# A change to a kernel

A Trainium2 kernel in raw Bass. Each change is traced through the code before it is run; then its result is given, and at the end why.

## The inputs

From the reference program:

~~~python
D_MODEL = 1024
BATCH = 1
SEQ = 512
DEPTH = 1
HEAD_DIM = 64
MIX_WIDTH = D_MODEL
ATTN_WIDTH = MIX_WIDTH // 2
ATTN_Q_HEADS = ATTN_WIDTH // HEAD_DIM
ATTN_KV_HEADS = 2
KV_WIDTH = ATTN_KV_HEADS * HEAD_DIM
WINDOW = 128
ATTN_BLOCK = 128
RWKV_WIDTH = MIX_WIDTH // 4
RWKV_HEADS = RWKV_WIDTH // HEAD_DIM
DECAY_LORA = 64
ICLR_LORA = 64
RWKV_LN_EPS = 64e-5
GLA_VAL_WIDTH = MIX_WIDTH // 4
GLA_HEADS = 4
GLA_VAL_DIM = GLA_VAL_WIDTH // GLA_HEADS
GLA_KEY_WIDTH = GLA_VAL_WIDTH // 2
GLA_KEY_DIM = GLA_KEY_WIDTH // GLA_HEADS
GLA_GATE_LORA = 16
GLA_GATE_NORMALIZER = 16.0
GLA_CHUNK = 64
IN_SPLITS = (ATTN_WIDTH, KV_WIDTH, KV_WIDTH, ATTN_WIDTH,
             3 * RWKV_WIDTH, RWKV_WIDTH,
             GLA_KEY_WIDTH, GLA_KEY_WIDTH, GLA_VAL_WIDTH, GLA_VAL_WIDTH)
IN_WIDTH = 2 * ATTN_WIDTH + 2 * KV_WIDTH + 4 * RWKV_WIDTH + 2 * GLA_KEY_WIDTH + 2 * GLA_VAL_WIDTH
NORM_EPS = 1e-6
DEPTH_2 = 2
N_META = 16
BLOCK_Q = 128
ROPE_THETA = 10000.0
RMS_EPS = 1e-6
def setup_inputs(seed=0):
    out = dict(first_inputs(seed))
    for name, value in second_inputs(seed + 1).items():
        if name != "x":
            out[name + "_2"] = value
    return out
def setup_inputs(seed=0):
    import zlib
    import numpy as np
    out = dict(_drawn_inputs(seed))
    spreads = {}
    factors = {'attn_sinks': 4.357,
     'rwkv_mu_w': 8.0,
     'rwkv_a0': 4.001,
     'rwkv_k_k': 5.165,
     'rwkv_k_a': 2.887,
     'rwkv_ln_w': 3.394,
     'rwkv_ln_b': 4.687,
     'gla_gk_b': 3.448,
     'gla_norm_w': 3.373,
     'da_lambda_q1_2': 8.0,
     'da_subln_2': 3.265,
     'dsa_norm_2': 4.327,
     'dsa_idx_k_norm_2': 5.623,
     'ffn_norm_2': 2.877,
     'ffn_conv_b_2': 2.923}
    for name, (base, spread) in spreads.items():
        noise = np.random.default_rng([zlib.crc32(name.encode()), seed]).standard_normal(out[name].shape)
        drawn = base * np.exp(spread * noise) if base else spread * noise
        out[name] = __import__('jax').numpy.asarray(drawn.astype(out[name].dtype))
    for name, factor in factors.items():
        out[name] = (out[name] * factor).astype(out[name].dtype)
    return out
~~~

## The kernel

This version passes the check below. Parts that the changes do not touch are left out, as marked.

~~~python
import math
from contextlib import ExitStack
import numpy as np
from concourse import mybir
P = 128
D = 1024
KT = D // P
T1 = 512
META = 16
T2 = T1 + META
HALF = T2 // 2
KEEP = META - 4
# ... lines 13 to 19 left out
BIG = 1e30
# ... lines 21 to 33 left out
N_ADA = 16
N_GATE = 8
N_IN1 = 26
# ... lines 37 to 41 left out
S_IN1 = N_ADA
# ... lines 43 to 54 left out
def build(nc, ins, out_t):
# ... lines 56 to 62 left out
    def sb(name, shape, dt=F32):
        return ctx.enter_context(nc.sbuf_tensor(name, shape, dt))
    def sem(name):
        return ctx.enter_context(nc.semaphore(name))
    class Steps:
        def __init__(self, eng, counter):
            self.eng, self.counter, self.n = eng, counter, 0
        def did(self, ins):
            ins.then_inc(self.counter, 1)
            self.n += 1
            return ins
        def settle(self):
            self.eng.wait_ge(self.counter, self.n)
        def link(self, ins):
            self.did(ins)
            self.settle()
    psum = ctx.enter_context(nc.psum_tensor("banks", [P, 8, 512], F32))
    h = sb("h", [P, KT, T2])
    cols = sb("cols", [P, NCOL])
    ident = sb("ident", [P, P])
    ones = sb("ones", [P, P])
    identb = sb("identb", [P, P], BF16)
    causalb = sb("causalb", [P, P], BF16)
    eye16b = sb("eye16b", [P, P], BF16)
    rs = sb("rs", [P, T2])
    ada = sb("ada", [P, 24])
    small = sb("small", [P, 64])
# ... lines 90 to 94 left out
    causalf = sb("causalf", [P, P])
    F32R = mybir.dt.float32r
    first = ExitStack()
    ARENA = 31040
    arena = first.enter_context(nc.sbuf_tensor("arena", [P, ARENA], F32))
# ... lines 100 to 103 left out
    norm_tmp = first.enter_context(nc.sbuf_tensor("norm_tmp", [P, T2], F32))
    class Carve:
        def __init__(self, base, size):
            self.base, self.size, self.at = base, size, 0
        def take(self, *dims):
            n = int(np.prod(dims))
            v = self.base[:, self.at:self.at + n]
            self.at += n
            assert self.at <= self.size, (self.at, self.size)
            names = "abcd"[:len(dims)]
            if len(dims) == 1:
                return v
            return v.rearrange("p (" + " ".join(names) + ") -> p " + " ".join(names), **dict(zip(names[:-1], dims[:-1])))
    def col(name, i=0, n=1):
        a = COL[name][0] + i
        return cols[:, a:a + n]
    c1 = Carve(arena, ARENA)
    bones = c1.take(P)
    agate = c1.take(4, T1)
    rgate = c1.take(2, T1)
    ggate = c1.take(2, T1)
    mix_at = c1.at
    mix = c1.take(8, T1)
# ... lines 127 to 130 left out
    zb = c1.take(6, T1 + 1)
    c1.take(10)
    sg = c1.take(2, T1)
    asig = c1.take(2, T1)
    front = c1.at
    gq = c1.take(T1)
    gk = c1.take(T1)
    gv = c1.take(2, T1)
    gz = c1.take(T1)
    low = c1.take(T1)
    glow = c1.take(T1)
    att_at = c1.at
# ... lines 143 to 148 left out
    tail_at = c1.at
    alibi = c1.take(8, 256)
    loraW = c1.take(KT, P)
    lora2 = c1.take(5, P)
    dmix = c1.take(T1)
    cond = c1.take(D)
    gate_w = c1.take(D)
# ... lines 156 to 195 stand in the diff
    ck = Carve(hn_raw, KT * (T2 + 1))
    r_t = ck.take(16, 64)
    r_wt = ck.take(16, 64)
    r_wtt = ck.take(16, 64)
    r_ub = ck.take(16, 64)
    r_u = r_t
    y1_buf = Carve(arena[:, front:ARENA], ARENA - front).take(KT, T1)
# ... lines 203 to 206 left out
    gblock = first.enter_context(nc.sbuf_tensor("gblock", [P, 256], F32))
    reset64 = first.enter_context(nc.sbuf_tensor("reset64", [P, T1], F32))
    reset128 = first.enter_context(nc.sbuf_tensor("reset128", [P, T1], F32))
    first.close()
    rounded = ExitStack()
    class Overlay:
        def __init__(self):
            self.at = 0
        def take(self, name, at, dims):
            if at > self.at:
                rounded.enter_context(nc.sbuf_tensor("ahead_of_" + name, [P, at - self.at], F32))
            self.at = at + int(np.prod(dims))
            return rounded.enter_context(nc.sbuf_tensor(name, [P, *dims], F32R))
# ... lines 220 to 250 left out
    cb.at = ARENA2 - 8 * 2 * T2 - 5 * 1024
# ... lines 252 to 272 left out
    heads_out.enter_context(nc.sbuf_tensor("ahead_of_o_lo", [P, 2 * T2], F32))
    o_lo = heads_out.enter_context(nc.sbuf_tensor("o_lo", [P, KT, T2], F32R))
    heads_out.enter_context(nc.sbuf_tensor("ahead_of_o_hi", [P, ARENA2 - 8 * 2 * T2 - 10 * T2], F32))
# ... lines 276 to 278 left out
    third.enter_context(nc.sbuf_tensor("tables_again", [P, 2 * T2], F32))
# ... lines 280 to 307 left out
    S = {n: sem(n) for n in names}
    block = ctx.enter_context(nc.Block())
    def bank(b, n=T1):
        return psum[:, b, 0:n]
# ... lines 312 to 319 left out
    ITEMS = 31
# ... lines 321 to 350 left out
    def items(v, i):
        return v[:, 8 * i:8 * i + 8]
    def eye64(n):
        return rmask[:, 256:320].rearrange("p (a m) -> p a m", a=1).to_broadcast([P, n, 64])
# ... lines 355 to 363 stand in the diff
        return v.rearrange("p (n a w) -> p n a w", a=2, w=1 << lv)[:, :, late, :]
    TILES = [(n, min(P, T2 - n * P)) for n in range(5)]
    EPS = 1e-6
    SELECTED = float(np.float32(-3e38))
# ... lines 368 to 417 left out
        earlier = n - S_SPLIT + 1
# ... lines 419 to 427 left out
    def tensor_block2(pe):
        mm = nc.tensor.matmul
# ... lines 430 to 435 left out
        def both(g, w, x, j, k, first, last, parts=ALL):
# ... lines 437 to 447 left out
        def project(s0, groups, v, free, after=None, parts=ALL, between=None):
# ... lines 449 to 771 left out
    def act_block2(act):
        A = nc.scalar.activation
        st = Steps(act, S["act_step"])
        st.n = 1
# ... lines 776 to 797 left out
        def scatter(i, p, dst):
            act.wait_ge(S["rope_done"], i + 1)
            for r in range(4):
                m = 4 * p + r
                for half, src in enumerate((rope_t(i, 0), rope_t(i, 3))):
                    at = 64 * (m % 2) + 32 * half
# ... lines 804 to 814 left out
        def da_attention():
            def exps(v):
# ... lines 817 to 820 left out
                for c in range(2):
                    if hd is None:
                        dst, src = halves(prob(v, c)), psum[:, 2 * c:2 * c + 2, 0:HALF]
                    else:
                        dst, src = prob(v, c)[:, 0:keys(n)], psum[:, 2 * (v % 2) + c, 0:keys(n)]
# ... lines 826 to 967 left out
    def vector_block2(ve, st):
        V = nc.vector
# ... lines 970 to 1046 left out
        def da_attention():
# ... lines 1048 to 1092 left out
            def scale(hd):
# ... lines 1094 to 1099 left out
            def low(j):
# ... lines 1101 to 1132 left out
        def dsa_attention():
            def soft(v):
# ... lines 1135 to 1138 left out
                if p is None:
                    V.tensor_tensor_reduce(out=halves(dsa_prob(v, 0)), in0=psum[:, 2 * (v % 2):2 * (v % 2) + 2, 0:HALF], in1=halves(sel[:, 3, :]),
                                           scale=-0.125, scalar=BIG, op0=ALU.add, op1=ALU.min, accum_out=stat[:, v % 4, 0:1]).then_inc(S["a_max"], 2)
# ... lines 1142 to 1155 left out
            def out(v):
                p, n = DSA_UNITS[v]
                src = psum[:, 6 + v % 2, 0:P]
# ... lines 1159 to 1274 left out
        st.link(V.scalar_tensor_tensor(out=halves(k_inv), in0=psum[:, 6:8, 0:HALF], scalar=1.0 / P, in1=halves(k_rs), op0=ALU.mult, op1=ALU.mult))
# ... lines 1276 to 1355 left out
    def _(sp):
# ... lines 1357 to 1395 left out
        def dsa_scatter(i):
            sp.wait_ge(S["rope_done"], i + 1)
            for r in range(4):
                m = 4 * ((i - 8) % 2 if i < 10 else (i - 10) % 4) + r
                dst = (qi_sb if i < 10 else qs if i < 14 else kz)[:, m // 2, :]
                for half, src in enumerate((rope_t(i, 0), rope_t(i, 3))):
                    at = 64 * (m % 2) + 32 * half
# ... lines 1403 to 1416 left out
    def _(pe):
        mm = nc.tensor.matmul
# ... lines 1419 to 1441 left out
        for q in range(4):
            for m in range(4 * q, 4 * q + 4):
                pe.wait_ge(w_loaded[m % RING], 16 * (m // RING + 1))
            for k in range(KT):
                r = slice(32 * (k % 4), 32 * (k % 4) + 32)
                at = 4 * (q % 2)
# ... lines 1448 to 1520 left out
        def s1_values(u):
# ... lines 1522 to 1526 left out
            if u >= 1:
                pe.wait_ge(S["s1_out"], u)
# ... lines 1529 to 1533 left out
            last.then_inc(S["s1_pv"], 1)
# ... lines 1535 to 1540 left out
        for g in range(12, N_IN1):
            def between(k, at=8 * (g - 12)):
                if at + k == 0:
                    s1_scores(0)
                if (at + k) % 7 == 6:
                    s1_step((at + k) // 7)
            in1(g + 5, g, between=between)
        s1_values(15)
        def column_sums(out, src):
            for n in range(4):
                last = mm(out[:, 2 * n:2 * n + 2], src[:, n * P:(n + 1) * P], bones[:, 0:P:64], start=True, stop=True)
            return last
        def spread_columns(out, src):
            for n in range(4):
                for s in range(2):
# ... lines 1556 to 1632 stand in the diff
            else:
                pe.wait_ge(S["r_masked"], 4 * k + 4)
            for m in (2 * TURNS[k], 2 * TURNS[k] + 1):
                at = 64 * (m % 8)
                for q, src in enumerate((r_zr[:, m, 0, :], r_z1[:, m, :], r_z2[:, m, :], zb[:, 4 + m // 8, 1 + at:65 + at])):
                    last = both_heads(lambda s: psum[64 * s:64 * s + 64, 4 * (k % 2) + 3, 256 * (m % 2) + 64 * q:256 * (m % 2) + 64 * q + 64],
                                      src, rmask[:, 256:320])
# ... lines 1640 to 1666 left out
        for lv in range(6):
# ... lines 1668 to 1729 left out
        for i in range(2):
            pe.wait_ge(S["r_ysb"], i + 1)
            mm(r_bank(i, 1), bones, sg[:, i, :], start=True, stop=True).then_inc(S["r_norm_pe"], 1)
        for i in range(2):
            pe.wait_ge(S["r_norm_act"], i + 1)
            column_sums(r_bank(i, 3), r_bon[:, i, :]).then_inc(S["r_norm_pe"], 1)
        for i in range(2):
            pe.wait_ge(S["r_norm_dve"], i + 5)
            spread_columns(r_bank(i, 0), r_cols[:, 16 + 8 * i:24 + 8 * i]).then_inc(S["r_norm_pe"], 1)
        for g in range(N_OUT):
            w = split_slot(S_OUT1 + g)
            for j, k in enumerate(MIX_ORDER):
                if g == 0:
                    pe.wait_ge(S["hn_ready"], 2 * KT + j + 1)
                last = three(bank(OUT_BANKS[g]), w, k, mix_hi(k), mix_lo(k), j == 0, j == KT - 1)
            last.then_inc(S["slot_used"], 1)
        pe.wait_ge(S["norm_sq"], KT + 3)
        norm_sums1(1)
        tensor_block2(pe)
    @block.gpsimd
# ... lines 1750 to 1759 stand in the diff
                    pool.wait_ge(S["r_masked"], 4 * i + 4)
                else:
                    pool.wait_ge(S["r_tps"], 2 * (lv - 2) + i + 1)
                    if lv == 2:
                        pool.wait_ge(S["x_upd"], i + 1)
                g.tensor_tensor(items(r_n[:, lv % 2], i), items(r_pr, i)[:, :, 0, :], lvlmask[:, lv:lv + 1, :].to_broadcast([P, 8, 64]),
# ... lines 1766 to 1768 left out
    def _(act):
        A = nc.scalar.activation
        st = Steps(act, S["act_step"])
# ... lines 1772 to 1774 left out
        for k in range(KT):
            if k % 4 == 0:
                act.wait_ge(S["x_in_2" if k else "x_in"], 16)
            A(hn1[:, k, 0:T1], h[:, k, META:T2], ACT.Square).then_inc(S["norm_sq"], 1)
        act.wait_ge(S["norm_var"], 1)
        A(rs[:, 0:T1], rs[:, 0:T1], ACT.Sqrt).then_inc(S["norm_std"], 1)
        for q in range(4):
            act.wait_ge(S["slot_used"], 4 * q + 4)
            A(ada_row[:, q, :], psum[:, 2 + q, :], ACT.Copy).then_inc(S["ada_copied"], 1)
        for k in range(KT):
            act.wait_ge(S["hn_ready"], k + 1)
            A(h1_hi(k), h1[:, k, 1:T1 + 1], ACT.Copy).then_inc(S["x_hi"], 1)
        weight_high(act, S_SPLIT)
        weight_high(act, S_SPLIT + 1)
        def take(item):
            if item < 8 and item != 0:
                act.wait_ge(S["slot_used"], S_IN1 + item + 1)
            elif item == 0:
                act.wait_ge(S["lora_done"], 1)
            elif item < 13:
                act.wait_ge(S["lora_done"], 2 + item - 8)
            else:
                act.wait_ge(S["slot_used"], S_IN1 + item - 5 + 1)
            return in_bank(item)
# ... lines 1799 to 1823 left out
        for j in range(2):
            take(10 + j)
            evac(asig[:, j, :], 10 + j, ACT.Sigmoid, bias=col("a0", j)).then_inc(done, 1)
        take(12)
        evac(gz, 12, ACT.Identity, bias=col("gk_b")).then_inc(done, 1)
        for j in range(4):
            ahead(8 + j)
            take(13 + j)
            evac(agate[:, j, :], 13 + j, ACT.Silu).then_inc(done, 1)
            if j == 0:
                act.wait_ge(S["g_absz"], 1)
                st.link(A(norm_tmp[:, 0:T1], norm_tmp[:, 0:T1], ACT.Exp))
                A(norm_tmp[:, 0:T1], norm_tmp[:, 0:T1], ACT.Ln, bias=1.0).then_inc(S["g_ln"], 1)
        act.wait_ge(S["v1_trans"], 1)
        A(v1tok, psum[:, 7, 0:512].rearrange("p (a b) -> p a b", a=4), ACT.Copy).then_inc(S["v1_tok"], 1)
        def s1_exp(u):
# ... lines 1840 to 1843 left out
            for s in range(2):
                A(p1[:, u % 2, s, 0:w], p1[:, u % 2, s, 0:w], ACT.Exp, bias=small[:, o + 2 + s:o + 3 + s],
                  accum_out=small[:, o + 4 + s:o + 5 + s])
            A(small[:, o + 6:o + 8], small[:, o + 6:o + 8], ACT.Exp).then_inc(S["s1_exp"], 1)
        def s1_copy(u):
# ... lines 1849 to 1851 left out
            if u >= 2:
                act.wait_ge(S["s1_pv"], u - 1)
            A(pt1[:, u % 2, 0:w], psum[:, 6, 0:w], ACT.Copy).then_inc(S["s1_pt"], 1)
        LATE = ([(zb[:, j, 1:T1 + 1], 1.0) for j in range(6)] + [(gq, 32.0 ** -0.5), (gk, 1.0)] + [(gv[:, j, :], 1.0) for j in range(2)]
                + [(rgate[:, j, :], 1.0) for j in range(2)] + [(ggate[:, j, :], 1.0) for j in range(2)])
        def late(j):
            dst, f = LATE[j]
# ... lines 1859 to 1864 stand in the diff
        s1_exp(0)
        for u in range(16):
            while 8 * taken + 7 <= 7 * u + 6 and taken < 14:
                late(taken)
                taken += 1
# ... lines 1870 to 1909 stand in the diff
            A(r_tok[:, m:m + 2, :, :], psum[:, 4 * (k % 2) + 3, :].rearrange("p (u q m) -> p u q m", u=2, q=4), ACT.Copy).then_inc(S["r_toksb"], 1)
        def r_copy(dst, i, b, **kw):
            return A(items(dst, i), r_bank(i, b).rearrange("p (u m) -> p u m", u=8), ACT.Copy, **kw)
        for lv in range(6):
# ... lines 1914 to 1922 left out
        for i in range(2):
            act.wait_ge(S["r_wps"], 2 + 2 * i + 2)
            r_copy(r_wt, i, 1, scale=-1.0).then_inc(S["r_wsb"], 1)
            act.wait_ge(S["r_ups"], i + 1)
            r_copy(r_ub, i, 3).then_inc(S["r_usb"], 1)
        def out_high(k):
            A(mix_hi(k), mix[:, k, :], ACT.Copy).then_inc(S["x_hi"], 1)
        for i in range(2):
            act.wait_ge(S["r_yps"], i + 1)
            A(sg[:, i, :], r_bank(i, 2), ACT.Copy).then_inc(S["r_ysb"], 1)
        act.wait_ge(S["s1_out"], 16)
        out_high(0)
        out_high(1)
        for i in range(2):
            act.wait_ge(S["r_norm_dve"], i + 1)
            A(r_bon[:, i, :], sg[:, i, :], ACT.Square).then_inc(S["r_norm_act"], 1)
        out_high(2)
        out_high(3)
        for i in range(2):
            act.wait_ge(S["r_norm_dve"], i + 3)
            A(r_cols[:, 16 + 8 * i:24 + 8 * i], r_cols[:, 16 + 8 * i:24 + 8 * i], ACT.Sqrt).then_inc(S["r_norm_act"], 1)
# ... lines 1944 to 1961 left out
    def _(ve):
        V = nc.vector
        st = Steps(ve, S["dve_step"])
# ... lines 1965 to 1978 left out
            st.link(V.tensor_tensor(ada[:, 4 * q:4 * q + 4], psum[:, (6, 7, 3, 2)[q], 0:4], col("ada_b", 4 * q, 4), ALU.add))
# ... lines 1980 to 2017 left out
        V.scalar_tensor_tensor(out=norm_tmp[:, 0:T1], in0=gz, scalar=-1.0, in1=gz, op0=ALU.mult, op1=ALU.min).then_inc(S["g_absz"], 1)
        weight_low(ve, S_IN1 + 8 + SPLIT)
        ve.wait_ge(S["g_ln"], 1)
        st.link(V.scalar_tensor_tensor(out=gz, in0=gz, scalar=0.0, in1=norm_tmp[:, 0:T1], op0=ALU.min, op1=ALU.subtract))
# ... lines 2022 to 2024 left out
        def s1_max(u):
# ... lines 2026 to 2039 left out
            V.tensor_scalar(small[:, o + 2:o + 4], small[:, o:o + 2], -1.0, None, ALU.mult).then_inc(S["s1_soft"], 1)
        def s1_normalise(u):
# ... lines 2042 to 2048 left out
            V.tensor_scalar(p1[:, u % 2, 1, 0:w], p1[:, u % 2, 1, 0:w], small[:, o + 5:o + 6], None, ALU.mult).then_inc(S["s1_prob"], 1)
        def s1_gate(u):
            n, g = divmod(u, 4)
            t = slice(n * P, (n + 1) * P)
            ve.wait_ge(S["s1_pv"], u + 1)
            V.tensor_tensor(mix[:, g, t], psum[:, 7, 0:P], agate[:, g, t], ALU.mult).then_inc(S["s1_out"], 1)
        s1_max(0)
        split = 0
        for u in range(16):
            s1_normalise(u)
            while 8 * split + 7 <= 7 * u + 6 and split < 14:
                weight_low(ve, S_IN1 + 12 + split + SPLIT)
                split += 1
            if u + 1 < 16:
                s1_max(u + 1)
            if u >= 1:
                s1_gate(u - 1)
            if 2 <= u < 8:
# ... lines 2067 to 2185 stand in the diff
            ve.wait_ge(S["r_tps"], i + 1)
            V.tensor_tensor(items(r_x, i)[:, :, 0, :], r_bank(i, 0).rearrange("p (u m) -> p u m", u=8), eye64(8), ALU.add).then_inc(S["x_upd"], 1)
        for lv in range(1, 5):
            for i in range(2):
                for b in range(2):
# ... lines 2191 to 2207 left out
        for i in range(2):
            ve.wait_ge(S["r_kps"], i + 1)
            V.tensor_tensor(r_s[:, 8 * i + 1:8 * i + 8], r_whole(i, 2, 7),
                            r_el[:, 8 * i:8 * i + 7].rearrange("p (u o) -> p u o", o=1).to_broadcast([P, 7, 64]), ALU.mult).then_inc(S["r_ssb"], 1)
# ... lines 2212 to 2220 left out
        def out_low(j):
            k = MIX_ORDER[j]
            ve.wait_ge(S["x_hi"], KT + j + 1)
            V.tensor_tensor(mix_lo(k), mix[:, k, :], mix_hi(k).bitcast(F32), ALU.subtract).then_inc(S["hn_ready"], 1)
        for i in range(2):
            ve.wait_ge(S["r_norm_pe"], i + 1)
            V.scalar_tensor_tensor(out=sg[:, i, :], in0=r_bank(i, 1), scalar=-1.0 / 64, in1=sg[:, i, :], op0=ALU.mult, op1=ALU.add).then_inc(S["r_norm_dve"], 1)
        out_low(0)
        out_low(1)
        for i in range(2):
            ve.wait_ge(S["r_norm_pe"], i + 3)
            V.tensor_scalar(r_cols[:, 16 + 8 * i:24 + 8 * i], r_bank(i, 3)[:, 0:8], 1.0 / 64, 64e-5, ALU.mult, ALU.add).then_inc(S["r_norm_dve"], 1)
        out_low(2)
        out_low(3)
        for i in range(2):
            ve.wait_ge(S["r_norm_act"], i + 3)
            V.reciprocal(r_cols[:, 16 + 8 * i:24 + 8 * i], r_cols[:, 16 + 8 * i:24 + 8 * i]).then_inc(S["r_norm_dve"], 1)
        out_low(4)
        out_low(5)
        for i in range(2):
            ve.wait_ge(S["r_norm_pe"], i + 5)
            st.link(V.scalar_tensor_tensor(out=r_kk[:, i, :], in0=sg[:, i, :], scalar=col("ln_w", i), in1=r_bank(i, 0), op0=ALU.mult, op1=ALU.mult))
            st.link(V.scalar_tensor_tensor(out=r_kk[:, i, :], in0=r_kk[:, i, :], scalar=col("ln_b", i), in1=mix[:, 4 + i, :], op0=ALU.add, op1=ALU.add))
            V.tensor_tensor(mix[:, 4 + i, :], r_kk[:, i, :], rgate[:, i, :], ALU.mult).then_inc(S["r_done"], 1)
        out_low(6)
# ... lines 2246 to 2251 stand in the diff
def _groups(w):
    k, m = w.shape
    return w.reshape(k // P, P, m // P, P).transpose(2, 1, 0, 3).reshape(m // P, P, k)
def _down(w):
# ... lines 2256 to 2268 left out
def _layout(a):
# ... lines 2270 to 2273 left out
    aq, ak, av, ag, rkv, rg, gq, gk, gv, gg = np.split(w_in, cut[:-1], axis=1)
# ... lines 2275 to 2338 left out
def _constants():
# ... lines 2340 to 2361 left out
    gblock = (i[:, None] // 32 == np.arange(256)[None, :] // 64)
# ... lines 2363 to 2373 left out
def kernel(**inputs):
# ... lines 2375 to 2378 left out
    ins = {k[3:]: nc.dram_tensor(k, v.shape, mybir.dt.from_np(v.dtype), kind="ExternalInput").ap() for k, v in arrays.items()}
# ... lines 2380 to 2384 left out
~~~

## The check

Each version is built for the chip and then run in the instruction-level simulator with its race detector on. The run must end, and the outputs must be finite and agree with the reference within bounds. A version can fail by a data race, a semaphore race, a deadlock, NaN or inf, wrong values, a read of memory that it has not written, or a refusal by the build. The simulator fills memory that was never written with NaN and refuses most reads of bytes that still belong to an earlier tile. The race detector takes semaphore waits and drains, with what follows from them, as order. Queue order serves between TensorE's matmuls and transposes, except in the row-tile case below; on another engine it does not order a compute instruction's write after an earlier compute instruction's read, whatever the distance. It also counts as data races, when nothing orders them, two engines on one PSUM bank and 32-partition quadrant, reads included; two matmuls from different row tiles of one tiling mode into one bank and quadrant; and two Pool instructions in which different Q7 cores both read or both write the same 16 partitions, the cores being counted from each operand's start partition. A wait on an engine's compute instruction covers its earlier compute instructions. Most reads of SBUF or PSUM bytes last written under another tensor's name are refused, padding included.

## Change 1, to the kernel above

~~~diff
--- before.py
+++ after.py
@@ -156,40 +156,43 @@
     h1_tail_at = c1.at
     c1.take(4, T1)
     cg = Carve(arena[:, att_at:ARENA], ARENA - att_at)
-    g_b = cg.take(T1)
+    g_b = norm_tmp[:, 0:T1]
     g_d = cg.take(2, T1)
     g_ql = cg.take(2, T1 // 2)
     g_sq = cg.take(2, T1)
     g_cols = cg.take(16)
     g_kl = cg.take(2, T1)
-    g_vz = cg.take(4, 4, P)
     g_vt = cg.take(4, 256)
     g_kt = cg.take(4, P)
+    g_s = cg.take(3, 256)
     g_qe = cg.take(T1)
     g_es = cg.take(2, T1)
+    g_end = att_at - front + cg.at
     ch = Carve(hn_raw, KT * (T2 + 1))
     g_at = ch.take(4, T1)
     g_kd = ch.take(T1)
-    g_s = ch.take(2, 256)
     g_o = ch.take(2, T1)
     cr = Carve(arena[:, front:ARENA], ARENA - front)
-    r_zr = cr.take(16, 2, 64)
-    r_z1 = cr.take(16, 64)
-    r_z2 = cr.take(16, 64)
-    r_early = cr.at
     r_pr = cr.take(16, 4, 64)
     r_tok_at = cr.at
     r_tok = cr.take(16, 4, 64)
     r_x = cr.take(16, 2, 64)
     r_n = cr.take(2, 16, 64)
+    cr.at = max(cr.at, g_end)
+    r_e_flat = cr.take(3 * 2 * T1)
+    r_kk = cr.take(2, T1)
     r_el = cr.take(16)
     r_cols = cr.take(32)
-    ce = Carve(arena[:, front + r_early:ARENA], 8192)
-    r_kk = ce.take(2, T1)
-    r_b = ce.take(2, T1)
-    r_bon = ce.take(2, T1)
-    r_e = ce.take(3, 2, T1)
-    r_dec = ce.take(2, T1)
+    r_e = r_e_flat.rearrange("p (e i t) -> p e i t", e=3, i=2)
+    r_zr = r_e_flat[:, 0:4 * T1].rearrange("p (q m t) -> p m q t", q=2, m=16)
+    r_z2 = r_e_flat[:, 4 * T1:6 * T1].rearrange("p (m t) -> p m t", m=16)
+    r_z1 = r_kk.rearrange("p i t -> p (i t)").rearrange("p (m t) -> p m t", m=16)
+    E_DEC, E_UP, E_DOWN = 0, 1, 2
+    agate_flat = agate.rearrange("p k t -> p (k t)")
+    r_b = agate_flat[:, 0:2 * T1].rearrange("p (i t) -> p i t", i=2)
+    r_bon = agate_flat[:, 2 * T1:4 * T1].rearrange("p (i t) -> p i t", i=2)
+    r_dec = sg
+    r_sq = mix[:, 4:6, :]
     r_mt = r_n[:, 0, :, :]
     r_s = r_n[:, 1, :, :]
     r_t1 = r_x[:, :, 0, :]
@@ -355,9 +358,10 @@
     def r_last(i, c):
         return 2 + 2 * (c - 1) + i + 1
     def g_e(lv):
-        return g_es[:, lv % 2, :]
+        return (low, glow, gz, g_es[:, 0, :], g_es[:, 1, :], low, glow)[lv]
     def y1(g):
         return y1_buf[:, g, :]
+    G_STATE_AT = ((7, 0), (7, 256), (4, 0))
     def g_o_sq(j):
         return g_sq[:, j, :]
     def g_half(v, lv, late):
@@ -1556,77 +1560,97 @@
                     last = mm(out[64 * s:64 * s + 64, n * P:(n + 1) * P], src[:, 2 * n + s:2 * n + s + 1].to_broadcast([P, 64]), ident[:, :],
                               start=True, stop=True)
             return last
-        for lv in range(8):
+        def g_scores(lv):
             if lv < 7:
                 pe.wait_ge(S["g_lvl"], lv + 1)
-            if lv == 0:
-                pe.wait_ge(S["s1_out"], 16)
-            else:
-                pe.wait_ge(S["g_taken"], 2 * lv)
+            if lv == 1:
+                pe.wait_ge(S["g_trc"], 3)
+                pe.wait_ge(S["g_sc"], 1)
+            elif lv:
+                pe.wait_ge(S["g_taken"], 2 * (lv - 1))
             for c in range(4):
                 t = slice(c * P, (c + 1) * P)
                 for hd in range(4):
                     r = slice(32 * hd, 32 * hd + 32)
+                    b = 4 * (lv % 2) + hd
                     if lv < 7:
                         o = slice(c * 64, (c + 1) * 64)
-                        last = mm(psum[:, hd, o], g_kl[r, lv % 2, t], g_ql[r, lv % 2, o], start=True, stop=True)
+                        last = mm(psum[:, b, o], g_kl[r, lv % 2, t], g_ql[r, lv % 2, o], start=True, stop=True)
                     else:
-                        last = mm(psum[:, hd, t], gk[r, t], gq[r, t], start=True, stop=True)
+                        last = mm(psum[:, b, t], gk[r, t], gq[r, t], start=True, stop=True)
                     if c == 3:
                         last.then_inc(S["g_score"], 1)
+        def g_outputs(c):
+            t = slice(c * P, (c + 1) * P)
+            for j in range(2):
+                if c:
+                    mm(psum[:, j, t], g_s[:, c - 1, j * P:(j + 1) * P], g_qe[:, t], start=True, stop=False)
+                for q in range(2):
+                    e = j * P + 64 * q
+                    last = mm(psum[64 * q:64 * q + 64, j, t], g_vt[:, c, e:e + 64], g_at[:, 2 * j + q, t], start=c == 0, stop=True)
+            last.then_inc(S["g_ops"], 1)
+        pe.wait_ge(S["in1_evac"], ITEMS)
+        pe.wait_ge(S["s1_out"], 16)
         for j in range(2):
             for c in range(4):
                 last = nc.tensor.transpose(psum[:, 4 + j, c * P:(c + 1) * P], gv[:, j, c * P:(c + 1) * P], ident[:, :])
             last.then_inc(S["g_tr"], 1)
+        g_scores(0)
         pe.wait_ge(S["g_qk"], 1)
-        for c in range(4):
+        for c in range(3):
             last = nc.tensor.transpose(psum[:, 6, c * P:(c + 1) * P], g_kd[:, c * P:(c + 1) * P], ident[:, :])
         last.then_inc(S["g_tr"], 1)
-        pe.wait_ge(S["g_trc"], 7)
+        pe.wait_ge(S["g_trc"], 3)
+        for c, at in enumerate(G_STATE_AT):
+            last = mm(psum[:, at[0], at[1]:at[1] + 256], g_kt[:, c, :], g_vt[:, c, :], start=True, stop=True)
+        last.then_inc(S["g_sd"], 1)
+        for lv in range(1, 8):
+            g_scores(lv)
+        pe.wait_ge(S["r_pointwise"], 1)
+        pe.wait_ge(S["g_taken"], 14)
+        for i in range(2):
+            last = column_sums(psum[:, 2, 8 * i:8 * i + 8], r_sq[:, i, :])
+        last.then_inc(S["r_sums"], 1)
         pe.wait_ge(S["g_taken"], 16)
-        for c in range(4):
-            t = slice(c * P, (c + 1) * P)
-            if c >= 1:
-                pe.wait_ge(S["g_sc"], c)
-            for j in range(2):
-                o = psum[:, j, t]
-                if c >= 1:
-                    mm(o, g_s[:, c % 2, j * P:(j + 1) * P], g_qe[:, t], start=True, stop=False)
-                for s in range(2):
-                    last = mm(o, g_vz[:, c, 2 * j + s, :], g_at[:, 2 * j + s, t], start=c == 0 and s == 0, stop=s == 1)
-            last.then_inc(S["g_ops"], 1)
-            if c < 3:
-                mm(psum[:, 7, 0:256], g_kt[:, c, :], g_vt[:, c, :], start=True, stop=True).then_inc(S["g_sd"], 1)
+        pe.wait_ge(S["g_qk"], 2)
+        g_outputs(0)
+        g_outputs(1)
+        pe.wait_ge(S["r_inputs"], 5)
+        for i in range(2):
+            last = spread_columns(bank(2 + i), r_cols[:, 8 * i:8 * i + 8])
+        last.then_inc(S["r_sums"], 1)
+        g_outputs(2)
+        pe.wait_ge(S["r_inputs"], 4)
+        for i in range(2):
+            last = mm(bank(4 + i), bones, r_bon[:, i, :], start=True, stop=True)
+        last.then_inc(S["r_sums"], 1)
+        g_outputs(3)
         for j in range(2):
             pe.wait_ge(S["g_osq"], j + 1)
-            column_sums(psum[:, 2 + j, 0:8], g_o_sq(j)).then_inc(S["g_osum"], 1)
-        for j in range(2):
-            pe.wait_ge(S["g_oinv"], j + 1)
-            spread_columns(bank(4 + j), g_cols[:, 8 * j:8 * j + 8]).then_inc(S["g_orow"], 1)
+            column_sums(psum[:, 6 + j, 0:8], g_o_sq(j)).then_inc(S["g_osum"], 1)
         def both_heads(out, lhs, rhs, start=True, stop=True):
             for s in range(2):
                 r = slice(64 * s, 64 * s + 64)
                 last = mm(out(s), lhs[r], rhs[r], start=start, stop=stop)
             return last
-        pe.wait_ge(S["r_pointwise"], 1)
-        for i in range(2):
-            last = column_sums(psum[:, 0, 8 * i:8 * i + 8], r_e[:, 0, i, :])
-        last.then_inc(S["r_sums"], 1)
-        pe.wait_ge(S["r_inputs"], 3)
-        for i in range(2):
-            last = mm(bank(3 + i), bones, r_bon[:, i, :], start=True, stop=True)
-        last.then_inc(S["r_sums"], 1)
-        pe.wait_ge(S["r_inputs"], 4)
-        for i in range(2):
-            last = spread_columns(bank(1 + i), r_cols[:, 8 * i:8 * i + 8])
-        last.then_inc(S["r_sums"], 1)
-        pe.wait_ge(S["r_inputs"], 5)
-        for m in range(16):
+        def products(m):
             o = 256 * (m % 2)
             both_heads(lambda s: psum[64 * s:64 * s + 64, m // 2, o:o + P], r_z1[:, m, :], r_zr[:, m, :, :])
             last = both_heads(lambda s: psum[64 * s:64 * s + 64, m // 2, o + P:o + 2 * P], r_z2[:, m, :], r_zr[:, m, :, :])
             if m % 2:
                 last.then_inc(S["r_prod"], 1)
+        pe.wait_ge(S["r_inputs"], 6)
+        for m in range(8):
+            products(m)
+        for j in range(2):
+            pe.wait_ge(S["g_oinv"], j + 1)
+            spread_columns(bank(6 + j), g_cols[:, 8 * j:8 * j + 8]).then_inc(S["g_orow"], 1)
+        pe.wait_ge(S["r_inputs"], 7)
+        for m in range(8, 12):
+            products(m)
+        pe.wait_ge(S["g_done"], 2)
+        for m in range(12, 16):
+            products(m)
         def turn(k):
             if k >= 2:
                 pe.wait_ge(S["r_toksb"], k - 1)
@@ -1750,10 +1774,24 @@
     def _(pool):
         g = nc.gpsimd
         g.memset(zb[:, :, 0:1], 0.0).then_inc(S["zeroed"], 1)
+        def g_distance(lv):
+            n = T1 // (2 << lv)
+            e, b = g_e(lv), g_b.rearrange("p (n w) -> p n w", w=2 << lv)
+            edge = b[:, :, (1 << lv) - 1:1 << lv].to_broadcast([P, n, 1 << lv])
+            g.tensor_tensor(g_half(e, lv, 1), b[:, :, 1 << lv:2 << lv], edge, ALU.subtract)
+            g.tensor_tensor(g_half(e, lv, 0), edge, b[:, :, 0:1 << lv], ALU.subtract).then_inc(S["g_diff"], 1)
+        pool.wait_ge(S["g_cum"], 1)
+        pool.wait_ge(S["lora_done"], 6)
+        for lv in range(3):
+            g_distance(lv)
+        pool.wait_ge(S["slot_used"], S_IN1 + N_IN1)
+        g.memset(g_at, 0.0).then_inc(S["g_zero"], 1)
         pool.wait_ge(S["s1_out"], 16)
         pool.wait_ge(S["s1_pv"], 16)
-        g.memset(g_at, 0.0).then_inc(S["g_zero"], 1)
-        g.memset(g_vz, 0.0).then_inc(S["g_zero"], 1)
+        for lv in range(3, 7):
+            if lv >= 5:
+                pool.wait_ge(S["g_lvl"], lv - 4)
+            g_distance(lv)
         for lv in range(1, 6):
             for i in range(2):
                 if lv == 1:
@@ -1859,6 +1897,9 @@
             ahead(12 + j)
             take(ALONE + j)
             evac(dst, ALONE + j, scale=f).then_inc(done, 1)
+        def g_power(lv):
+            act.wait_ge(S["g_diff"], lv + 1)
+            A(g_e(lv), g_e(lv), ACT.Exp, scale=1.0 / 16).then_inc(S["g_exp"], 1)
         act.wait_ge(S["cond_in"], 16)
         A(cond, cond, ACT.Silu).then_inc(S["c_silu"], 1)
         taken = 0
@@ -1870,40 +1911,38 @@
             s1_copy(u)
             if u + 1 < 16:
                 s1_exp(u + 1)
+            if 8 <= u < 11:
+                g_power(u - 8)
         while taken < 14:
             late(taken)
             taken += 1
-        act.wait_ge(S["g_cum"], 1)
+        act.wait_ge(S["g_cum"], 2)
+        A(g_d[:, 1, :], g_d[:, 1, :], ACT.Exp, scale=1.0 / 16).then_inc(S["g_exp"], 1)
         A(g_d[:, 0, :], g_b, ACT.Exp, scale=1.0 / 16).then_inc(S["g_exp"], 1)
-        A(g_d[:, 1, :], g_d[:, 1, :], ACT.Exp, scale=1.0 / 16).then_inc(S["g_exp"], 1)
-        for lv in range(7):
-            act.wait_ge(S["g_diff"], lv + 1)
-            A(g_e(lv), g_e(lv), ACT.Exp, scale=1.0 / 16).then_inc(S["g_exp"], 1)
+        for j in range(2):
+            act.wait_ge(S["g_tr"], j + 1)
+            A(g_vt[:, :, j * P:(j + 1) * P], psum[:, 4 + j, 0:512].rearrange("p (c m) -> p c m", c=4), ACT.Copy).then_inc(S["g_trc"], 1)
+        act.wait_ge(S["g_tr"], 3)
+        A(g_kt[:, 0:3, :], psum[:, 6, 0:384].rearrange("p (c m) -> p c m", c=3), ACT.Copy).then_inc(S["g_trc"], 1)
+        for lv in range(3, 7):
+            g_power(lv)
+        act.wait_ge(S["r_inputs"], 1)
+        A(r_sq, r_kk, ACT.Square).then_inc(S["r_pointwise"], 1)
         A(rgate, rgate, ACT.Silu)
         A(ggate, ggate, ACT.Silu)
-        act.wait_ge(S["g_zero"], 2)
-        for j in range(2):
-            act.wait_ge(S["g_tr"], j + 1)
-            src = psum[:, 4 + j, 0:512].rearrange("p (c m) -> p c m", c=4)
-            A(g_vt[:, :, j * P:(j + 1) * P], src, ACT.Copy).then_inc(S["g_trc"], 1)
-            for s in range(2):
-                A(g_vz[:, :, 2 * j + s, 64 * s:64 * s + 64], src[:, :, 64 * s:64 * s + 64], ACT.Copy).then_inc(S["g_trc"], 1)
-        act.wait_ge(S["g_tr"], 3)
-        A(g_kt, psum[:, 6, 0:512].rearrange("p (c m) -> p c m", c=4), ACT.Copy).then_inc(S["g_trc"], 1)
+        act.wait_ge(S["r_inputs"], 2)
+        A(r_e[:, E_DOWN], r_b, ACT.Exp, scale=-1.0)
+        A(r_e[:, E_UP], r_b, ACT.Exp).then_inc(S["r_pointwise"], 1)
+        act.wait_ge(S["r_inputs"], 3)
+        A(r_e[:, E_DEC], r_dec, ACT.Exp).then_inc(S["r_pointwise"], 1)
+        act.wait_ge(S["r_sums"], 1)
+        A(r_cols[:, 0:16], psum[:, 2, 0:16], ACT.Sqrt).then_inc(S["r_pointwise"], 1)
         act.wait_ge(S["g_ost"], 4)
         for j in range(2):
             A(g_o_sq(j), g_o[:, j, :], ACT.Square).then_inc(S["g_osq"], 1)
         for j in range(2):
             act.wait_ge(S["g_ovar"], j + 1)
             A(g_cols[:, 8 * j:8 * j + 8], g_cols[:, 8 * j:8 * j + 8], ACT.Sqrt).then_inc(S["g_ostd"], 1)
-        act.wait_ge(S["r_inputs"], 1)
-        A(r_e[:, 0], r_kk, ACT.Square).then_inc(S["r_pointwise"], 1)
-        act.wait_ge(S["r_sums"], 1)
-        A(r_cols[:, 0:16], psum[:, 0, 0:16], ACT.Sqrt).then_inc(S["r_pointwise"], 1)
-        act.wait_ge(S["r_inputs"], 2)
-        A(r_e[:, 1], r_b, ACT.Exp, scale=-1.0)
-        A(r_e[:, 2], r_b, ACT.Exp)
-        A(r_e[:, 0], r_dec, ACT.Exp).then_inc(S["r_pointwise"], 1)
         def r_tokens(k):
             act.wait_ge(S["r_tokps"], k + 1)
             m = 2 * TURNS[k]
@@ -2067,119 +2106,131 @@
                 token_mix(u - 2)
             elif u >= 8:
                 gate_sum(u - 8)
+            if u == 3:
+                ve.wait_ge(S["consts_in"], 16 * 9)
+                V.tensor_tensor_scan(g_b, reset128[:, :], gz, 0.0, ALU.mult, ALU.add).then_inc(S["g_cum"], 1)
         s1_gate(15)
-        ve.wait_ge(S["consts_in"], 16 * 9)
-        V.tensor_copy(identb[:, :], ident[:, :])
-        V.tensor_scalar(causalb[:, :], causalf[:, :], -1.0, None, ALU.mult)
-        V.tensor_copy(eye16b[0:16, :].rearrange("p (a m) -> p a m", a=8), ident[0:16, 0:16].rearrange("p (a m) -> p a m", a=1).to_broadcast([16, 8, 16]))
-        ve.wait_ge(S["gate_used"], N_GATE)
-        st.link(V.tensor_tensor(ada[:, 16:24], ada[:, 16:24], col("ada_b", 16, 8), ALU.add))
-        st.link(V.tensor_tensor(small[:, 16:24], ada[:, 16:24], col("norm_post", 0, 8), ALU.mult))
         ve.wait_ge(S["in1_evac"], ITEMS)
         ve.wait_ge(S["s1_out"], 16)
-        st.link(V.tensor_tensor_scan(g_b, reset128[:, :], gz, 0.0, ALU.mult, ALU.add))
+        ve.wait_ge(S["s1_pv"], 16)
+        ve.wait_ge(S["g_cum"], 1)
         b128 = g_b.rearrange("p (n w) -> p n w", w=P)
         V.tensor_tensor(g_d[:, 1, :].rearrange("p (n w) -> p n w", w=P), b128[:, :, P - 1:P].to_broadcast([P, 4, P]), b128, ALU.subtract).then_inc(S["g_cum"], 1)
-        ve.wait_ge(S["g_exp"], 2)
-        V.tensor_tensor(g_qe, gq, g_d[:, 0, :], ALU.mult)
-        V.tensor_tensor(g_kd, gk, g_d[:, 1, :], ALU.mult).then_inc(S["g_qk"], 1)
-        def g_distance(lv):
-            s = 1 << lv
-            n = T1 // (2 * s)
-            e, b = g_e(lv), g_b.rearrange("p (n w) -> p n w", w=2 * s)
-            edge = b[:, :, s - 1:s].to_broadcast([P, n, s])
-            V.tensor_tensor(g_half(e, lv, 1), b[:, :, s:2 * s], edge, ALU.subtract)
-            V.tensor_tensor(g_half(e, lv, 0), edge, b[:, :, 0:s], ALU.subtract).then_inc(S["g_diff"], 1)
+        def g_level(lv):
+            ve.wait_ge(S["g_exp"], lv + 1 if lv < 3 else lv + 3)
+            V.tensor_tensor(g_ql[:, lv % 2, :].rearrange("p (n w) -> p n w", w=1 << lv), g_half(gq, lv, 1), g_half(g_e(lv), lv, 1), ALU.mult)
+            V.tensor_tensor(g_kl[:, lv % 2, :], gk, g_e(lv), ALU.mult).then_inc(S["g_lvl"], 1)
         def g_take(lv):
             if lv == 0:
                 ve.wait_ge(S["g_zero"], 1)
             for hd in range(0, 4, 2):
                 ve.wait_ge(S["g_score"], 4 * lv + hd + 2)
+                b = 4 * (lv % 2) + hd
+                if lv:
+                    ve.wait_ge(S["g_taken"], 2 * (lv - 1) + hd // 2 + 1)
                 if lv < 7:
                     at = g_at[:, hd:hd + 2, :].rearrange("p h (n a w) -> p h n a w", a=2, w=1 << lv)[:, :, :, 1, :]
                     shape = [P, 2, T1 // 2]
                     V.copy_predicated(at, glamask[:, lv:lv + 1, :].to_broadcast(shape).rearrange("p h (n w) -> p h n w", w=1 << lv),
-                                      psum[:, hd:hd + 2, 0:T1 // 2].rearrange("p h (n w) -> p h n w", w=1 << lv)).then_inc(S["g_taken"], 1)
+                                      psum[:, b:b + 2, 0:T1 // 2].rearrange("p h (n w) -> p h n w", w=1 << lv)).then_inc(S["g_taken"], 1)
                 else:
                     for h in (hd, hd + 1):
                         last = V.copy_predicated(g_at[:, h, :].rearrange("p (c m) -> p c m", c=4), diagmask[:, :].rearrange("p (a m) -> p a m", a=1).to_broadcast([P, 4, P]),
-                                                 psum[:, h, :].rearrange("p (c m) -> p c m", c=4))
+                                                 psum[:, b + h - hd, :].rearrange("p (c m) -> p c m", c=4))
                     last.then_inc(S["g_taken"], 1)
-        for lv in range(7):
-            g_distance(lv)
-            if lv >= 1:
-                g_take(lv - 1)
-            ve.wait_ge(S["g_exp"], 2 + lv + 1)
-            V.tensor_tensor(g_ql[:, lv % 2, :].rearrange("p (n w) -> p n w", w=1 << lv), g_half(gq, lv, 1), g_half(g_e(lv), lv, 1), ALU.mult)
-            V.tensor_tensor(g_kl[:, lv % 2, :], gk, g_e(lv), ALU.mult).then_inc(S["g_lvl"], 1)
-        g_take(6)
-        g_take(7)
-        for c in range(4):
-            t = slice(c * P, (c + 1) * P)
+        zr, zk, zv = (zb[:, 2 * q:2 * q + 2, 1:T1 + 1] for q in range(3))
+        def g_state():
+            ve.wait_ge(S["g_sd"], 1)
+            for c, at in enumerate(G_STATE_AT):
+                st.did(V.tensor_tensor(g_s[:, c, :], psum[:, at[0], at[1]:at[1] + 256], gblock[:, :], ALU.mult))
+            st.settle()
+            st.link(V.scalar_tensor_tensor(out=g_s[:, 1, :], in0=g_s[:, 0, :], scalar=g_d[:, 0, 2 * P - 1:2 * P], in1=g_s[:, 1, :], op0=ALU.mult, op1=ALU.add))
+            V.scalar_tensor_tensor(out=g_s[:, 2, :], in0=g_s[:, 1, :], scalar=g_d[:, 0, 3 * P - 1:3 * P], in1=g_s[:, 2, :],
+                                   op0=ALU.mult, op1=ALU.add).then_inc(S["g_sc"], 1)
+        def g_out(c):
             ve.wait_ge(S["g_ops"], c + 1)
-            V.tensor_copy(g_o[:, 0:2, t], psum[:, 0:2, t]).then_inc(S["g_ost"], 1)
-            if c < 3:
-                ve.wait_ge(S["g_sd"], c + 1)
-                nxt = g_s[:, (c + 1) % 2, :]
-                if c == 0:
-                    V.tensor_tensor(nxt, psum[:, 7, 0:256], gblock[:, :], ALU.mult).then_inc(S["g_sc"], 1)
-                else:
-                    st.link(V.tensor_tensor(nxt, psum[:, 7, 0:256], gblock[:, :], ALU.mult))
-                    V.scalar_tensor_tensor(out=nxt, in0=g_s[:, c % 2, :], scalar=g_d[:, 0, (c + 1) * P - 1:(c + 1) * P], in1=nxt,
-                                           op0=ALU.mult, op1=ALU.add).then_inc(S["g_sc"], 1)
-        for j in range(2):
-            ve.wait_ge(S["g_osum"], j + 1)
-            V.tensor_scalar(g_cols[:, 8 * j:8 * j + 8], psum[:, 2 + j, 0:8], 1.0 / 64, 1e-5, ALU.mult, ALU.add).then_inc(S["g_ovar"], 1)
-        for j in range(2):
-            ve.wait_ge(S["g_ostd"], j + 1)
-            V.reciprocal(g_cols[:, 8 * j:8 * j + 8], g_cols[:, 8 * j:8 * j + 8]).then_inc(S["g_oinv"], 1)
-        for j in range(2):
-            ve.wait_ge(S["g_orow"], j + 1)
-            st.link(V.scalar_tensor_tensor(out=g_kl[:, j, :], in0=bank(4 + j), scalar=col("gla_norm"), in1=g_o[:, j, :], op0=ALU.mult, op1=ALU.mult))
-            V.tensor_tensor(mix[:, 6 + j, :], g_kl[:, j, :], ggate[:, j, :], ALU.mult).then_inc(S["g_done"], 1)
-        zr, zk, zv = (zb[:, 2 * q:2 * q + 2, 1:T1 + 1] for q in range(3))
+            V.tensor_copy(g_o[:, 0:2, c * P:(c + 1) * P], psum[:, 0:2, c * P:(c + 1) * P]).then_inc(S["g_ost"], 1)
+        g_level(0)
+        ve.wait_ge(S["g_exp"], 4)
+        V.tensor_tensor(g_kd, gk, g_d[:, 1, :], ALU.mult).then_inc(S["g_qk"], 1)
+        g_level(1)
+        ve.wait_ge(S["g_exp"], 5)
+        V.tensor_tensor(g_qe, gq, g_d[:, 0, :], ALU.mult).then_inc(S["g_qk"], 1)
         for i in range(2):
             last = V.tensor_scalar(r_kk[:, i, :], zk[:, i, :], col("k_k", i), None, ALU.mult)
         last.then_inc(S["r_inputs"], 1)
         st.did(V.tensor_scalar(r_dec, sg, -math.exp(-0.5), None, ALU.mult))
         st.link(V.tensor_scalar(small[:, 40:42], col("k_a", 0, 2), -1.0, 1.0, ALU.mult, ALU.add))
-        for i in range(2):
-            st.did(V.tensor_tensor_scan(r_b[:, i, :], reset64[:, :], r_dec[:, i, :], 0.0, ALU.mult, ALU.add))
+        g_take(0)
+        g_state()
+        g_level(2)
+        for i in range(2):
+            last = V.tensor_tensor_scan(r_b[:, i, :], reset64[:, :], r_dec[:, i, :], 0.0, ALU.mult, ALU.add)
+        last.then_inc(S["r_inputs"], 1)
+        g_take(1)
+        g_level(3)
+        g_take(2)
+        g_level(4)
+        g_take(3)
+        g_level(5)
+        g_take(4)
+        g_level(6)
+        g_take(5)
+        ve.wait_ge(S["r_inputs"], 2)
+        V.tensor_tensor(r_dec, r_b, r_dec, ALU.subtract).then_inc(S["r_inputs"], 1)
+        g_take(6)
         for i in range(2):
             st.did(V.tensor_scalar(r_bon[:, i, :], asig[:, i, :], col("k_a", i), small[:, 40 + i:41 + i], ALU.mult, ALU.add))
         st.settle()
-        V.tensor_tensor(r_dec, r_b, r_dec, ALU.subtract).then_inc(S["r_inputs"], 1)
+        g_take(7)
         st.link(V.tensor_tensor(zk, zk, r_bon, ALU.mult))
         for i in range(2):
             last = V.scalar_tensor_tensor(out=r_bon[:, i, :], in0=zr[:, i, :], scalar=col("r_k", i), in1=zk[:, i, :], op0=ALU.mult, op1=ALU.mult)
         last.then_inc(S["r_inputs"], 1)
-        ve.wait_ge(S["r_pointwise"], 2)
+        ve.wait_ge(S["r_pointwise"], 4)
         st.link(V.tensor_scalar(r_cols[:, 0:16], r_cols[:, 0:16], 1e-12, None, ALU.max))
         V.reciprocal(r_cols[:, 0:16], r_cols[:, 0:16]).then_inc(S["r_inputs"], 1)
-        def in_chunks(v):
-            return v.rearrange("p i (c t) -> p i c t", c=8)
-        def z_chunks(v):
-            return v.rearrange("p (i c) t -> p i c t", i=2)
+        st.link(V.tensor_copy(r_el.rearrange("p (i c o) -> p i c o", i=2, o=1), r_e[:, E_UP].rearrange("p i (c t) -> p i c t", c=8)[:, :, :, 63:64]))
+        st.did(V.tensor_tensor(r_e[:, E_UP], zr, r_e[:, E_UP], ALU.mult))
+        g_out(0)
+        ve.wait_ge(S["r_sums"], 2)
+        st.link(V.tensor_tensor(r_kk, r_kk, psum[:, 2:4, :], ALU.mult))
+        g_out(1)
+        st.did(V.tensor_tensor(r_e[:, E_DEC], r_kk, r_e[:, E_DEC], ALU.mult))
+        st.settle()
+        st.link(V.tensor_tensor(r_kk, r_kk, asig, ALU.mult))
+        g_out(2)
+        st.link(V.tensor_tensor(r_kk, r_kk, r_e[:, E_DOWN], ALU.mult))
+        g_out(3)
+        V.tensor_tensor(r_e[:, E_DOWN], zk, r_e[:, E_DOWN], ALU.mult).then_inc(S["r_inputs"], 1)
         ve.wait_ge(S["r_sums"], 3)
-        st.link(V.tensor_tensor(r_kk, r_kk, psum[:, 1:3, :], ALU.mult))
-        ve.wait_ge(S["r_pointwise"], 3)
-        V.tensor_tensor(z_chunks(r_zr[:, :, 0, :]), in_chunks(r_kk), in_chunks(r_e[:, 0]), ALU.mult)
-        st.did(V.tensor_tensor(r_kk, r_kk, asig, ALU.mult))
-        V.tensor_tensor(z_chunks(r_zr[:, :, 1, :]), in_chunks(zr), in_chunks(r_e[:, 2]), ALU.mult)
-        V.tensor_tensor(z_chunks(r_z2), in_chunks(zk), in_chunks(r_e[:, 1]), ALU.mult)
-        st.settle()
-        V.tensor_tensor(z_chunks(r_z1), in_chunks(r_kk), in_chunks(r_e[:, 1]), ALU.mult)
-        V.tensor_copy(r_el.rearrange("p (i c o) -> p i c o", i=2, o=1), in_chunks(r_e[:, 2])[:, :, :, 63:64])
-        ve.wait_ge(S["r_sums"], 2)
-        V.tensor_tensor(mix[:, 4:6, :], psum[:, 3:5, :], zv, ALU.mult).then_inc(S["r_inputs"], 1)
+        V.tensor_tensor(mix[:, 4:6, :], psum[:, 4:6, :], zv, ALU.mult).then_inc(S["r_inputs"], 1)
         masks = rmask[:, 0:256].rearrange("p (a m) -> p a m", a=1).to_broadcast([P, 2, 256])
-        for i in range(2):
-            for b in range(4 * i, 4 * i + 4):
-                ve.wait_ge(S["r_prod"], b + 1)
-                V.tensor_tensor(r_pr[:, 2 * b:2 * b + 2].rearrange("p u q m -> p u (q m)"), psum[:, b, :].rearrange("p (u m) -> p u m", u=2),
-                                masks, ALU.mult).then_inc(S["r_masked"], 1)
+        def masked(b):
+            ve.wait_ge(S["r_prod"], b + 1)
+            V.tensor_tensor(r_pr[:, 2 * b:2 * b + 2].rearrange("p u q m -> p u (q m)"), psum[:, b, :].rearrange("p (u m) -> p u m", u=2),
+                            masks, ALU.mult).then_inc(S["r_masked"], 1)
+        def first_level(i):
             ve.wait_ge(S["r_masked"], 4 * i + 4)
             V.tensor_tensor(items(r_n[:, 0], i), items(r_pr, i)[:, :, 0, :], lvlmask[:, 0:1, :].to_broadcast([P, 8, 64]), ALU.mult).then_inc(S["r_n0"], 1)
+        for j in range(2):
+            ve.wait_ge(S["g_osum"], j + 1)
+            V.tensor_scalar(g_cols[:, 8 * j:8 * j + 8], psum[:, 6 + j, 0:8], 1.0 / 64, 1e-5, ALU.mult, ALU.add).then_inc(S["g_ovar"], 1)
+        masked(0)
+        masked(1)
+        for j in range(2):
+            ve.wait_ge(S["g_ostd"], j + 1)
+            V.reciprocal(g_cols[:, 8 * j:8 * j + 8], g_cols[:, 8 * j:8 * j + 8]).then_inc(S["g_oinv"], 1)
+        masked(2)
+        masked(3)
+        for j in range(2):
+            ve.wait_ge(S["g_orow"], j + 1)
+            st.link(V.scalar_tensor_tensor(out=g_kl[:, j, :], in0=bank(6 + j), scalar=col("gla_norm"), in1=g_o[:, j, :], op0=ALU.mult, op1=ALU.mult))
+            V.tensor_tensor(mix[:, 6 + j, :], g_kl[:, j, :], ggate[:, j, :], ALU.mult).then_inc(S["g_done"], 1)
+        first_level(0)
+        for b in range(4, 8):
+            masked(b)
+        first_level(1)
         for i in range(2):
             ve.wait_ge(S["r_n0"], i + 1)
             V.tensor_tensor(items(r_x, i)[:, :, 1, :], items(r_n[:, 0], i), eye64(8), ALU.add)
@@ -2246,6 +2297,12 @@
         out_low(7)
         for g in range(N_OUT - SPLIT):
             weight_low(ve, S_OUT1 + g + SPLIT)
+        V.tensor_copy(identb[:, :], ident[:, :])
+        V.tensor_scalar(causalb[:, :], causalf[:, :], -1.0, None, ALU.mult)
+        V.tensor_copy(eye16b[0:16, :].rearrange("p (a m) -> p a m", a=8), ident[0:16, 0:16].rearrange("p (a m) -> p a m", a=1).to_broadcast([16, 8, 16]))
+        ve.wait_ge(S["gate_used"], N_GATE)
+        st.link(V.tensor_tensor(ada[:, 16:24], ada[:, 16:24], col("ada_b", 16, 8), ALU.add))
+        st.link(V.tensor_tensor(small[:, 16:24], ada[:, 16:24], col("norm_post", 0, 8), ALU.mult))
         V.tensor_tensor(stat2[:, 0:2], col("lam_q", 0, 2), col("lam_k", 0, 2), ALU.mult).then_inc(S["once_dve"], 1)
         vector_block2(ve, st)
     ctx.close()
~~~

### Trace

**Step 1. The diff, hunk by hunk.**
- Hunk 1: `g_b` moves into `norm_tmp`; `g_vz` goes; `g_s` becomes 3×256 in `cg`. `r_e`, `r_kk` go above `g_end`; `r_zr`, `r_z2` alias `r_e_flat`, `r_z1` aliases `r_kk`. `r_b`, `r_bon` alias `agate`, `r_dec = sg`, `r_sq = mix[:, 4:6]`.
- Hunk 2: `g_e` uses `low, glow, gz, g_es`; `G_STATE_AT` names banks 7, 7, 4.
- Hunk 3 (TensorE): scores alternate banks 0-3 and 4-7; three state matmuls; `g_outputs` writes 64-partition halves; RWKV sums in banks 2-5, GLA norms in 6-7.
- Hunk 4 (Pool): takes `g_distance`; new waits `g_cum`, `lora_done`, `slot_used`, `g_lvl`.
- Hunks 5, 6 (ScalarE): `g_power`, new `g_exp` and `r_pointwise` order, three `g_trc` increments.
- Hunk 7 (VectorE): scan at `u == 3`; GLA and RWKV interleaved.
- Hunk 8: constant copies and `ada` move to the end.

**Step 2. Space.** `cg`: 1024+512+1024+16+1024+1024+512+768+512+1024 = 7440, less than before, since `g_vz` (2048) and `g_b` are gone. `att_at - front` = 512·5+1024 = 3584, so `g_end` = 11024. `cr` before the jump: 4096+4096+2048+2048 = 12288, which is larger, so the `max` keeps 12288. The end is 12288+3072+1024+48 = 16432; the old end was 4096+12288+48 = 16432, the same. `r_kk`, at 15360 and up, lies past every GLA buffer.

**Step 3. Counters.** `g_exp`: levels 0-2 give 1-3, `g_d[:, 1]` gives 4, `g_d[:, 0]` gives 5, levels 3-6 give 6-9. `g_level` waits 1, 2, 3, then `lv + 3` = 6..9, matching. `r_inputs`: 1 `r_kk`, 2 scans, 3 subtract, 4 `r_bon`, 5 reciprocal, 6 `E_DOWN`, 7 `mix`. `r_sums`: 1 column sums, 2 spread, 3 bonus; VectorE waits 2 for `psum[:, 2:4]` and 3 for `psum[:, 4:6]`. `r_pointwise`: Square 1, `E_UP` 2, `E_DEC` 3, Sqrt 4. Each counter has one producing engine.

**Step 4. Deadlock?** Level 1 scores wait `g_sc` 1; `g_state` needs `g_sd`, which TensorE raises before `for lv in range(1, 8)`. Pool level 5 waits `g_lvl` 1, level 6 waits 2, both raised before `g_level(5)`. ScalarE's Sqrt waits `r_sums` 1, which needs `g_taken` 14; `g_take(6)` comes before `r_pointwise` 4 on VectorE. `g_outputs(2)` follows `r_inputs` 5, and `g_out(2)` comes later still. No cycle in the printed lines.

**Step 5. Early Pool work.** Does Pool overwrite `gz` before the scan reads it? `pool.wait_ge(S["g_cum"], 1)` is the scan's own increment. Consecutive distances write disjoint halves and read `g_b` on the same 128 partitions from partition 0, so each core keeps its 16. The producer of `lora_done` 6 and the last readers of `hn_raw` before the `g_at` memset are in lines left out. Reuse of `low` at level 5: ScalarE wrote it (`g_exp` 1), `g_level(0)` read it and raised `g_lvl` 1, the value Pool waits for.

**Step 6. Score banks.** Level lv ≥ 2 waits `g_taken` 2(lv−1), both takes of level lv−2 on the same four banks: level 2 waits 2, level 7 waits 12. Level 1 writes banks 4-7 after `g_trc` 3 (copies out of 4, 5, 6) and `g_sc` 1 (reads of 7 and 4). The state matmul into bank 4 follows `g_trc` 3. `g_kl[:, 0]` rewritten by `g_level(2)`: `g_take(0)` has already waited `g_score` 4, the last level-0 matmul.

**Step 7. Banks 0 and 1 in `g_outputs`.** TensorE lines: `g_outputs(0)`, `g_outputs(1)` back to back; then `pe.wait_ge(S["r_inputs"], 5)`, spread, `g_outputs(2)`; then `r_inputs` 4, `g_outputs(3)`. Each call writes `psum[:, j, t]`, j = 0, 1, over all four quadrants. VectorE's `g_out(c)` waits `g_ops` c+1 and copies `psum[:, 0:2, c*P:(c+1)*P]`.
The old loop had `pe.wait_ge(S["g_sc"], c)` before chunk c, and that increment followed the copy of chunk c−1 on VectorE. The wait went with the removed block; no `g_ost` wait exists on TensorE.
Is `g_out(0)` ordered against later chunks? It waits `g_ops` 1 only, which covers chunk 0's matmuls. Chunk 1's matmuls were issued before `r_inputs` 5, but nothing VectorE has waited on covers them: `r_pointwise` 4 rests on `r_sums` 1, raised before `g_outputs(0)`. Chunk 2 waits `r_inputs` 5, the reciprocal, which precedes `g_out(0)` by two instructions, so it says nothing about the copy. `r_inputs` 4 is earlier still.
So `g_out(0)` reads columns 0-127 of banks 0-1 while chunks 1, 2, 3 write columns 128-511 of the same banks with no order either way. The Trainium skill, page PSUM — Partial Sum Buffer, states that two engines collide on one bank and quadrant even at disjoint columns, and the check counts this as a data race. `g_out(1)` (after `r_sums` 2, raised before chunk 2) is likewise unordered against chunks 2 and 3, and `g_out(2)` against chunk 3.

**Step 8. Accumulation in `g_outputs`.** Chunk c ≥ 1: the `start=True` matmul clears bits of bank j on all quadrants and sets them on columns t; the half matmuls add there. Chunk 0 halves each start on their own two quadrants. Values hold; all operands span 128 partitions.

**Step 9. Bank 2.** `column_sums` writes bank 2 after `g_taken` 14; take 6 is the last reader of banks 0-3, take 7 reads 4-7. Spread overwrites bank 2 after `r_inputs` 5, which follows the Sqrt through `r_pointwise` 4. Bonus matmuls into banks 4-5 come after `g_taken` 16. Products into banks 0-3 wait `r_inputs` 6, placed after `g_out(3)`.

**Step 10. Same-engine neighbours on VectorE.** The `r_bon` rewrite reads `zk` behind a `st.link`. `r_dec` in place: the subtract waits `r_inputs` 2. `r_kk * asig` follows `st.settle()` after the read for `E_DEC`. The write of `mix[:, 4:6]` over `r_sq` follows `r_sums` 3, covering the column sums. `r_b` over `agate` follows `s1_out` 16.

**Step 11. Moved constants.** The readers of `identb`, `causalb`, `eye16b`, `small[:, 16:24]` are in lines left out; `once_dve` follows them.

**Step 12. Weighing.** Space, counts and waits close. The fault in step 7 rests on printed lines and holds on every schedule, since no semaphore chain links `g_out(0)` to chunks 1-3: TensorE writes and a VectorE read on banks 0-1, same quadrants. Unseen Pool hazards of step 5 would be met earlier but are only possible. The forecast is a PSUM bank data race in the GLA output stage.

Verdict before the run: it fails with a data race (chance of passing: 7 in 100).

### Result

The version failed with a data race.

~~~text
PsumBankConflict: PSUM bank conflict (core 0): DVE READ(banks) and the earlier PE WRITE(banks) both use PSUM bank 0, partitions 0-31, and nothing orders them: the earlier instruction is PE instruction #980 and engine DVE is only synchronized with PE instructions through #979.
Prior Instruction I-1872 :  PE Matmult out=[dt.float32@banks_set+128:[[4096, 128], [1, 128]]] in=[dt.float32@arena_set+23072:[[31040, 128], [1, 128]], dt.float32@arena_set+22176:[[31040, 128], [1, 128]]] start_tensor_calc=True stop_tensor_calc=False tile_size=(128, 128) tile_position=(0, 0) 
Current Instruction I-17237 : DVE TensorCopy wait:S[g_ops]>=1 out=[dt.float32@hn_raw_set+2560:[[4232, 128], [512, 2], [1, 128]]] in=[dt.float32@banks_set:[[4096, 128], [512, 2], [1, 128]]]  update:S[g_ost]++1
~~~

## Trying a fix

Step 7 found this. PE instruction #980, the `start=True` matmul of `g_outputs(1)` at column 128, is unordered against `g_out(0)`, whose `g_ops` 1 covers PE only through #979. This repair holds every chunk c ≥ 1 until `g_ost` reaches c; inside `g_outputs` that covers all three.

~~~diff
--- before.py
+++ after.py
@@ -1582,4 +1582,6 @@
                         last.then_inc(S["g_score"], 1)
         def g_outputs(c):
+            if c:
+                pe.wait_ge(S["g_ost"], c)
             t = slice(c * P, (c + 1) * P)
             for j in range(2):
~~~

Chunk c now follows the copy of chunk c-1, and that copy already follows its own matmuls. No cycle appears: `g_out(0)` needs only `r_sums` 1 and `g_ops` 1; `g_out(1)` needs `r_sums` 2, raised before `g_outputs(2)`; `g_out(2)` needs `g_ops` 3. Each `g_ost` increment is ordered after the previous wait. Counts and space stay the same. The remaining risk is a hidden second fault in left-out lines: Pool's early writes, other users of `norm_tmp`, or moved constants. Chance of passing: 72 in 100.

The patched version passed the check.

The run confirms that the `g_ost` wait orders each copy before the next chunk's matmuls; the patched version was not run on a chip. The patch cures the fault and gives up issuing `g_outputs(1)` straight after `g_outputs(0)`. The forecast's "needs only `r_sums` 1 and `g_ops` 1" is false: `g_out(0)` also stands behind `r_pointwise` 4 and the instructions before it. That adds no cycle, since none of them needs chunk 1.

## Why change 1 failed

The deciding rule comes from the message and agrees with the Trainium skill, page PSUM — Partial Sum Buffer: two engines on one bank and quadrant collide even at disjoint columns. Before the change, `pe.wait_ge(S["g_sc"], c)` held chunk c until after the copy of chunk c−1.

A chip can be harmed: in the failing version `g_outputs(2)` and the copy in `g_out(0)` are both released after `r_inputs` 5, and an overlap raises `PSUM_COLLISION` with wrong reads (not run).

The trace in hindsight. Step 7 decided it, and its reading holds. The further pairs it listed (`g_out(0)` and `g_out(1)` against chunks 2 and 3, `g_out(2)` against chunk 3) are not reported by the message, which names one pair only; the patched version closes them with the `g_ost` wait before each chunk after the first.

Steps 5 and 11 rested on left-out lines: `lora_done` 6, the last readers of `hn_raw`, the readers of the moved constants. The patched version keeps that code unchanged and passed, which settles those doubts for the simulator, not for the chip.

To carry over. When a change drops or replaces a wait in a loop where TensorE fills column slices of a PSUM bank that another engine copies out, test each copy against every later chunk's matmuls by bank and quadrant, not by column. A wait on chunk c's increment covers chunk c and earlier only.
